# Two-layer hybrid model: RWKV, LRU, retention, forgetting attention, cross-attention, MLP

A Trainium2 kernel in Tile, and a series of changes to it. Each change is traced through the code, then its result is given.

Each layer projects the normalised activations `hT` through four mixers, then runs an output projection, cross-attention over a 256-row memory, and an MLP. Dense products split every operand into a high and a low F32R part and accumulate three matmuls in PSUM. Intermediate results pass through DRAM tiles such as `pj`, `vf`, `cd` and `od`. Most stages are Python generators; `weave` and counted `next` calls decide the order in which their instructions are traced. The framework derives semaphores from that order, and SBUF and PSUM tiles share slots by tag (`wh`, `wl`, `x`, `g`, `h`, `xs`, `ps_u`, `ps_d`, `ps_r`), first written in code order.

## The inputs

The reference program's inputs, by name, type and shape:

~~~text
x: float32 [1, 1024, 1024]
mem: float32 [1, 256, 1024]
norm_mix_pre: float32 [2, 1024]
norm_mix_post: float32 [2, 1024]
norm_xa_pre: float32 [2, 1024]
norm_xa_post: float32 [2, 1024]
norm_mem: float32 [2, 1024]
norm_mlp_pre: float32 [2, 1024]
norm_mlp_post: float32 [2, 1024]
w_in: float32 [2, 1024, 3332]
w_out: float32 [2, 1024, 1024]
fox_f_bias: float32 [2, 4]
lru_conv_w: float32 [2, 4, 256]
lru_conv_b: float32 [2, 256]
lru_ra_w: float32 [2, 4, 64, 64]
lru_ra_b: float32 [2, 256]
lru_ri_w: float32 [2, 4, 64, 64]
lru_ri_b: float32 [2, 256]
lru_lambda: float32 [2, 256]
rwkv_mu: float32 [2, 1024]
rwkv_w0: float32 [2, 256]
rwkv_w2: float32 [2, 64, 256]
rwkv_a0: float32 [2, 256]
rwkv_a2: float32 [2, 64, 256]
rwkv_g2: float32 [2, 128, 256]
rwkv_k_k: float32 [2, 256]
rwkv_k_a: float32 [2, 256]
rwkv_r_k: float32 [2, 4, 64]
rwkv_gn_w: float32 [2, 256]
rwkv_gn_b: float32 [2, 256]
rwkv_v0: float32 [1, 256]
rwkv_v1: float32 [1, 256, 32]
rwkv_v2: float32 [1, 32, 256]
ret_gn_w: float32 [2, 256]
xa_wq: float32 [2, 1024, 1024]
xa_wk: float32 [2, 1024, 1024]
xa_wv: float32 [2, 1024, 1024]
xa_wo: float32 [2, 1024, 1024]
mlp_w1: float32 [2, 1024, 4096]
mlp_w2: float32 [2, 4096, 1024]
~~~

## The kernel

This version passes the check below. Parts that the changes do not touch are left out, as marked.

~~~python
from contextlib import ExitStack
import concourse.bass as bass
import concourse.tile as tile
from concourse import mybir
F32 = mybir.dt.float32
F32R = mybir.dt.float32r
BF16 = mybir.dt.bfloat16
AF = mybir.ActivationFunctionType
ALU = mybir.AluOpType
AX = mybir.AxisListType
PSUM = bass.MemoryType.PSUM
DRAM = bass.MemoryType.DRAM
D = 1024
S = 1024
MEM = 256
L = 2
G = 256
FF = 4096
EPS = 1e-6
GN_EPS = 64e-5
NT = S // 128
PP = {}
LAG = 2
N0, N1, LRU_N, RET0 = 3, 3, 3, 20
def _pp_layout():
    off = 0
    for name, n in (
        ("mu", 8), ("w0", 2), ("a0", 2), ("k_k", 2), ("k_a", 2), ("r_k", 2), ("v0", 2),
        ("conv_w", 8), ("conv_b", 2), ("ra_b", 2), ("ri_b", 2), ("lam", 2), ("ret_w", 2),
        ("gn_w", 4), ("gn_b", 4), ("f_b", 4),
    ):
        PP[name] = (off, n)
        off += n
    return off
NPP = _pp_layout()
def seq(*gens):
    for g in gens:
        yield from g
def alternate(*gens):
    gens = list(gens)
    while gens:
        gens = [g for g in gens if next(g, gens) is not gens]
        yield
class Kern:
    def __init__(self, ctx, tc, I, out):
# ... lines 46 to 49 left out
        pool = lambda name, **kw: ctx.enter_context(tc.tile_pool(name=name, **kw))
# ... lines 51 to 59 left out
    def nm(self, s):
        self.n += 1
        return f"{s}_{self.n}"
    def open_region(self, name):
# ... lines 64 to 66 left out
        self.reg = self.regctx.enter_context(self.tc.tile_pool(name=self.nm("reg" + name), bufs=1, reuse_waits="tile"))
    def slot(self, tag, shape=(128, 1024), dtype=F32, name="t"):
        return (self.reg if tag == "r" else self.big).tile(list(shape), dtype, name=self.nm(name), tag=tag, bufs=self.nb[tag])
    def psum(self, tag, shape=(128, 512), name="p"):
        full = self.ps.tile([128, 512], F32, name=self.nm(name), tag="ps_" + tag, bufs=self.npb[tag])
        n = 1
        for s in shape[1:]:
            n *= s
        ap = full[0:shape[0], 0:n]
        if len(shape) == 3:
            ap = ap.rearrange("p (a b) -> p a b", a=shape[1])
        elif len(shape) == 4:
            ap = ap.rearrange("p (a b c) -> p a b c", a=shape[1], b=shape[2])
        return ap
    def small(self, shape, tag, bufs=2):
        return self.sm.tile(list(shape), F32, name=self.nm(tag), tag=tag, bufs=bufs)
    def dram(self, shape, name):
        return self.dr.tile(list(shape), F32, name=self.nm(name), tag=self.nm("d" + name))
    def dma(self, out, in_):
        return self.nc.sync.dma_start(out, in_)
    def consts(self):
        nc = self.nc
        self.ident = self.cst.tile([128, 128], F32, name="ident")
        self.dma(self.ident, self.I["ident"])
        self.identb = self.cst.tile([128, 128], BF16, name="identb")
# ... lines 92 to 94 left out
        self.cmaskb = self.cst.tile([128, 128], BF16, name="cmaskb")
        nc.vector.tensor_copy(self.cmaskb, cm)
        self.neghalf = self.cst.tile([128, 16], F32, name="neghalf")
        nc.vector.memset(self.neghalf, -0.5)
        self.pp = self.cst.tile([128, L, NPP], F32, name="pp")
        self.dma(self.pp, self.I["pp"].rearrange("l p n -> p l n"))
        self.pd = self.cst.tile([128, L, 24], F32, name="pd")
        pp, pd = self.pp, self.pd
        def col(name):
            o, n = PP[name]
            return pp[:, :, o:o + n]
        for i, name in enumerate(("w0", "a0", "v0", "ra_b", "ri_b", "ret_w")):
            nc.vector.tensor_scalar(pd[:, :, 2 * i:2 * i + 2], col(name), 0.5, None, ALU.mult)
        nc.vector.tensor_scalar(pd[:, :, 12:14], col("k_a"), -1.0, 1.0, ALU.mult, ALU.add)
# ... lines 109 to 111 left out
        nc.scalar.activation(t, lam, AF.Abs)
        nc.scalar.activation(t, t, AF.Exp, scale=-1.0)
        nc.scalar.activation(t, t, AF.Ln, bias=1.0)
        m = self.small([128, L, 2], "lam1", 1)
# ... lines 116 to 118 left out
    def par(self, l, name, i, rows=slice(0, 128)):
        o, n = PP[name]
        return self.pp[rows, l, o + i:o + i + 1]
# ... lines 122 to 124 left out
    def split(self, h, lo, src):
        self.nc.scalar.copy(h, src)
        self.nc.vector.tensor_tensor(lo, src, h, ALU.subtract)
    def wunit(self, src, n=1024, tags=("wh", "wl")):
        raw = self.slot("wr", name="wraw")
        self.dma(raw[:, 0:n], src)
        h = self.slot(tags[0], dtype=F32R, name="wh")
        lo = self.slot(tags[1], dtype=F32R, name="wl")
        self.split(h[:, 0:n], lo[:, 0:n], raw[:, 0:n])
        return h, lo
    def mm3(self, ps, wh, wl, xh, xl, first, last):
        mm = self.nc.tensor.matmul
        mm(ps, wh, xl, start=first, stop=False)
        mm(ps, wh, xh, start=False, stop=False)
        mm(ps, wl, xh, start=False, stop=last)
    def dense_fm_y(self, units, hT, evac, ahead=3, paired=0):
        units = list(units)
        n = len(units) - paired
        ws = [self.wunit(u) for _, u in units[0:ahead]]
        for i, half in [(i, h) for i in range(n) for h in (0, 1)] + [(i, h) for h in (0, 1) for i in range(n, n + paired)]:
            if half == 0 and i + ahead < len(units):
                ws.append(self.wunit(units[i + ahead][1]))
            wh, wl = (w.rearrange("p (k c) -> p k c", k=8) for w in ws[i])
            ps = self.psum("d")
            for k in range(8):
                xh, xl = hT[half][k // 2]
                self.mm3(ps, wh[:, k], wl[:, k], xh[:, k % 2], xl[:, k % 2], k == 0, k == 7)
                if k < 7:
                    yield
            evac(units[i][0], half, ps)
            yield
    def mm3m(self, ps, xh, xl, wh, wl, first, last):
        mm = self.nc.tensor.matmul
        mm(ps, xl, wh, start=first, stop=False)
        mm(ps, xh, wh, start=False, stop=False)
        mm(ps, xh, wl, start=False, stop=last)
    def dense_fm(self, units, hT, evac, group=4, halves=(0, 1), ws=None):
        units = list(units)
        for g0 in range(0, len(units), group):
# ... lines 164 to 181 left out
    def gain(self, l, i):
        g = self.slot("g", name="gain")
        self.dma(g, self.I["gains"][l, i:i + 1, :].partition_broadcast(128))
        return g
    def new_hT(self, tag):
        r = []
        for half in range(2):
            r.append([
                tuple(self.slot(tag, (128, 2, 512), F32R, name="hT") for _ in range(2))
                for _ in range(4)
            ])
        return r
    def hT_half(self, tag):
        return [
            tuple(self.slot(tag, (128, 2, 512), F32R, name="hT") for _ in range(2))
            for _ in range(4)
        ]
    def scaled(self, x, g):
        nc = self.nc
        xs = self.slot("xs", name="xsn")
        ss = self.small([128, 1], "ssn", 3)
        nc.scalar.activation(xs, x, AF.Square, accum_out=ss)
        r = self.rstd(ss, D, EPS)
        nc.vector.scalar_tensor_tensor(xs, x, r, g, ALU.mult, ALU.mult)
        return xs
    def turn(self, xs, dst, c0, pst="u"):
        nc = self.nc
        for b in range(2):
# ... lines 210 to 213 left out
            for j in range(2):
                h, lo = dst(2 * b + j)
                self.split(h[:, :, c0:c0 + 128], lo[:, :, c0:c0 + 128], pt[:, 2 * j:2 * j + 2, :])
    def pre_norm(self, x, g, dst, c0):
        self.turn(self.scaled(x, g), dst, c0)
    def post_norm(self, ya, yb, x, g, pst="u"):
        nc = self.nc
        V = nc.vector
# ... lines 222 to 228 left out
        for y, sl in ((ya, slice(0, 512)), (yb, slice(512, 1024))):
            V.tensor_tensor(y, y, g[:, sl], ALU.mult)
            V.scalar_tensor_tensor(x[:, sl], y, r, x[:, sl], ALU.mult, ALU.add)
    def turn_late(self, late, dst, tag, pst="u"):
        xs, tt = late.pop(0)
        half, c0 = tt // 4, (tt % 4) * 128
        if tt % 4 == 0:
            dst[half] = self.hT_half(tag)
        self.turn(xs, lambda kp: dst[half][kp], c0, pst)
    def load_x(self, xd, tt):
        x = self.slot("x", name="x")
        self.dma(x, xd[tt])
        return x
    def out_proj(self, w, src, gpost, gpre, xin, xout, tw, tag, dst):
        ws = [[], []]
        def weights(n):
            for kp in range(4):
                u = self.wunit(w[n, kp], tags=("wh", "wl") if n == 0 else (tw, tw))
                ws[n].append(tuple(t.rearrange("p (k c) -> p k c", k=2) for t in u))
        weights(0)
        gp = gn = None
        late = []
        for half in range(2):
            ops, y0 = [], []
            for n in range(2):
                for j in range(4):
                    tt = 4 * half + j
                    if n == 0:
# ... lines 257 to 261 left out
                        self.split(mh, ml, raw)
                        ops.append((mh, ml))
                    elif ws[1] == []:
                        weights(1)
                        gp = self.gain(*gpost)
                        gn = self.gain(*gpre)
                    mh, ml = ops[j]
                    ps = self.psum("d" if n else "u")
                    for k in range(8):
                        wh, wl = ws[n][k // 2]
                        self.mm3m(ps, mh[:, k], ml[:, k], wh[:, k % 2], wl[:, k % 2], k == 0, k == 7)
                        if k < 7:
                            yield
                    if n == 0:
                        y0.append(ps)
                    else:
                        x = self.load_x(xin, tt)
                        self.post_norm(y0[j], ps, x, gp, "r")
                        self.dma(xout[tt], x)
                        late.append((self.scaled(x, gn), tt))
                    if len(late) > 2 or late and n == 0:
                        self.turn_late(late, dst, tag, "r")
                    yield
        while late:
            self.turn_late(late, dst, tag, "r")
    def first_norm(self):
        gn = self.gain(0, 0)
        xin = self.xd[0]
        dst = [None, None]
        for tt in range(NT):
            half, c0 = tt // 4, (tt % 4) * 128
            if tt % 4 == 0:
                dst[half] = self.hT_half("h")
            x = self.load_x(xin, tt)
            self.pre_norm(x, gn, lambda kp: dst[half][kp], c0)
        return dst
    def spill(self, dst, half, ps, st, scale=1.0):
        nc = self.nc
        if half == 0:
            st[0] = self.slot("xs", name="spl")
        nc.scalar.activation(st[0][:, 512 * half:512 * half + 512], ps, AF.Copy, scale=scale)
        if half == 1:
            self.dma(dst, st[0])
    def w_in_fm(self, l, units, hT, dsts, scale=1.0):
        nc = self.nc
        W = self.I["w_fm"]
        def evac(m, half, ps):
            st = self.slot("xs", (128, 512), name="spl")
            nc.scalar.activation(st, ps, AF.Copy, scale=scale)
            self.dma(dsts[m][:, 512 * half:512 * half + 512], st)
        yield from self.dense_fm_y([(i, W[l, m]) for i, m in enumerate(units)], hT, evac)
    def w_in_tm(self, hT, w, dst):
        nc = self.nc
        ws = [self.wunit(w[kp]) for kp in range(4)]
        ws = [tuple(t.rearrange("p (k c) -> p k c", k=2) for t in u) for u in ws]
        for tt in range(NT):
            half, c0 = tt // 4, (tt % 4) * 128
            ps = self.psum("d")
            for k in range(8):
                xh, xl = hT[half][k // 2]
                wh, wl = ws[k // 2]
                self.mm3m(ps, xh[:, k % 2, c0:c0 + 128], xl[:, k % 2, c0:c0 + 128], wh[:, k % 2], wl[:, k % 2],
                          k == 0, k == 7)
                if k < 7:
                    yield
            st = self.slot("xs", (128, 512), name="spt")
            nc.scalar.copy(st, ps)
            self.dma(dst[tt], st)
            yield
    def w_in_vf(self, l, hT, dst):
        nc = self.nc
        W = self.I["w_vf"]
        ws = []
        for k0, n in ((0, 3), (3, 3), (6, 2)):
            h, lo = self.wunit(W[l, :, k0 * 260:(k0 + n) * 260], n * 260)
            for j in range(n):
                ws.append((h[:, j * 260:(j + 1) * 260], lo[:, j * 260:(j + 1) * 260]))
        for tt in range(NT):
            half, c0 = tt // 4, (tt % 4) * 128
            ps = self.psum("d", (128, 260))
            for k in range(8):
                xh, xl = hT[half][k // 2]
                wh, wl = ws[k]
                self.mm3m(ps, xh[:, k % 2, c0:c0 + 128], xl[:, k % 2, c0:c0 + 128], wh, wl, k == 0, k == 7)
                if k % 2:
                    yield
            st = self.slot("xs", (128, 260), name="spt")
            nc.scalar.copy(st, ps)
            self.dma(dst[tt], st)
            yield
    def q(self, shape=(128, 2, 256), name="rq", dtype=F32):
        return self.reg.tile(list(shape), dtype, name=self.nm(name), tag="q", bufs=32)
    def rwkv_setup(self, l, proj, vout, vfirst, mixd):
        st = dict(l=l, proj=proj, vout=vout, vfirst=vfirst, mixd=mixd)
        halo = self.small([128, 8, 1], f"halo{l}", 1)
        self.nc.vector.memset(halo, 0.0)
        M = self.small([128, 2, 64], "M", 2)
        self.nc.vector.memset(M, 0.0)
        c = self.q((128, 512), "rwc")
        self.dma(c, self.I["rwkc"][:, 0:512])
        sc = self.q((128, 288), "rws")
        self.dma(sc, self.I["rwkc"][:, 512:800])
        w = self.q((128, 512), "rww")
        self.dma(w, self.I["rw_w"][l, :, 0:512])
        st.update(halo=halo, M=M, msk=c[:, 0:128], bon=c[:, 128:256],
                  sel=c[0:4, 256:512].rearrange("p (a b) -> p a b", a=2), scm=sc[:, 0:256], m16=sc[:, 256:288],
                  w2a2=w[:, 0:256], g2=w[:, 256:512])
        if l > 0:
            v = self.q((128, 320), "rwv")
            self.dma(v, self.I["rw_w"][l, :, 512:832])
            st.update(v1=v[:, 0:64].rearrange("p (a b) -> p a b", a=2), v2=v[0:32, 64:320])
        return st
    def rwkv_prep(self, st, qr, o):
        nc = self.nc
        V, A, P, T = nc.vector, nc.scalar, nc.gpsimd, nc.tensor
# ... lines 377 to 381 left out
        R = self.q
        BON = st["bon"]
        o["qr"] = qr
        def shifted(i, E):
# ... lines 386 to 389 left out
            for ct in range(2):
                A.activation(d[:, ct], raw[:, ct], AF.Copy, scale=self.pd[:, l, 16 + 2 * i + ct:17 + 2 * i + ct])
                A.activation(raw[:, ct], raw[:, ct], AF.Copy, scale=self.par(l, "mu", 2 * i + ct))
            E.tensor_tensor(d[:, :, 1:256], d[:, :, 1:256], raw[:, :, 0:255], ALU.add)
            hl = halo[:, 2 * i:2 * i + 2, :]
# ... lines 395 to 399 left out
        A.activation(wg[0:64, 0], wg[0:64, 0], AF.Tanh)
        A.activation(wg[:, 1], wg[:, 1], AF.Tanh, scale=0.5)
        V.tensor_scalar(wg[:, 1], wg[:, 1], 0.5, 0.5, ALU.mult, ALU.add)
        k = shifted(1, V)
# ... lines 404 to 407 left out
        for ct in range(2):
            T.matmul(pu[:, ct], st["w2a2"][0:64, ct * 128:ct * 128 + 128], wg[0:64, 0], start=True, stop=True)
            A.activation(ld[:, ct], pu[:, ct], AF.Tanh, bias=self.half(l, "w0", ct), scale=0.5)
        c1 = -0.5 * float(2.718281828459045 ** -0.5)
        V.tensor_scalar(c2(ld), c2(ld), c1, c1, ALU.mult, ALU.add)
# ... lines 413 to 415 left out
        A.activation(c2(Pt), c2(cum), AF.Exp)
        A.activation(c2(cum), c2(cum), AF.Exp, scale=-1.0)
        Pinv = cum
        pend = self.small([128, 2, 4], "pend", 3)
# ... lines 420 to 424 left out
        for ct in range(2):
            T.matmul(pu[:, ct], st["w2a2"][64:128, ct * 128:ct * 128 + 128], wg[64:128, 0], start=True, stop=True)
            A.activation(a[:, ct], pu[:, ct], AF.Tanh, bias=self.half(l, "a0", ct), scale=0.5)
        V.tensor_scalar(c2(a), c2(a), 0.5, 0.5, ALU.mult, ALU.add)
        yield
# ... lines 430 to 466 left out
        AR = [R((128, 4, 2, 64), name="AR") for _ in range(2)]
        BK = [R((128, 4, 2, 64), name="BK") for _ in range(2)]
# ... lines 469 to 501 left out
        X = [R((128, 4, 128), name="X") for _ in range(2)]
# ... lines 503 to 541 left out
    def rwkv_solve(self, st, o):
        nc = self.nc
        V, A, P, T = nc.vector, nc.scalar, nc.gpsimd, nc.tensor
        R = self.q
        Aa, td, qr = o["Aa"], o["td"], o["qr"]
        B = R((32, 2, 16, 16), name="Tb")
# ... lines 548 to 550 left out
        W = [R((128, 2, 2, 2, 64), name="W") for _ in range(2)]
# ... lines 552 to 650 left out
    def rwkv_chain(self, st, o):
        nc = self.nc
        V, A, P, T = nc.vector, nc.scalar, nc.gpsimd, nc.tensor
        AR, Ar, X, Rs, W, AkV, pend = (o[n] for n in ("AR", "Ar", "X", "Rs", "W", "AkV", "pend"))
        M = st["M"]
        heads = [(ct, h, slice(64 * h, 64 * h + 64)) for ct in range(2) for h in range(2)]
        for c in range(4):
# ... lines 658 to 661 left out
            MP = self.small([128, 2, 64], "MP", 1)
            P.tensor_tensor(MP, M, pend[:, :, c:c + 1].to_broadcast([128, 2, 64]), ALU.mult)
            Z = self.small([128, 2, 64], "Z", 2)
# ... lines 665 to 683 left out
            M = st["M"] = Mn
            yield
    def rwkv_out(self, st, o):
        nc = self.nc
        V, A, P, T = nc.vector, nc.scalar, nc.gpsimd, nc.tensor
        l, qr = st["l"], o["qr"]
        c2 = lambda ap: ap.rearrange("p a b -> p (a b)")
        Y = o["AkV"]
# ... lines 692 to 717 left out
    def lru(self, l, proj, mixd):
        nc = self.nc
        V, A, P, T = nc.vector, nc.scalar, nc.gpsimd, nc.tensor
        wt = self.small([128, 2, 2, 64], "lrw", 1)
        self.dma(wt.rearrange("p a b c -> p (a b c)"), self.I["lru_w"][l])
        for ct in range(2):
            xb = self.slot("x", name="lxb")
            self.dma(xb, proj[ct])
            xc = self.slot("x", name="lxc")
            th = self.slot("g", name="lth")
            ti = self.slot("g", name="lti")
            cw = lambda j: self.par(l, "conv_w", 2 * j + ct)
            V.tensor_scalar(xc, xb, cw(3), self.par(l, "conv_b", ct), ALU.mult, ALU.add)
            for j in range(3):
                s = 3 - j
                V.scalar_tensor_tensor(xc[:, s:S], xb[:, 0:S - s], cw(j), xc[:, s:S], ALU.mult, ALU.add)
                yield
            yb = xb
            self.dma(yb, proj[2 + ct])
            for half in range(2):
                sl = slice(512 * half, 512 * half + 512)
                for gate, dst, b in ((0, th, "ra_b"), (1, ti, "ri_b")):
                    pg = self.psum("u")
                    for h in range(2):
                        rs = slice(64 * h, 64 * h + 64)
                        T.matmul(pg[rs], wt[rs, gate, ct], xc[rs, sl], start=True, stop=True)
                    A.activation(dst[:, sl], pg, AF.Tanh, bias=self.half(l, b, ct), scale=0.5)
                    yield
            m2 = self.pd[:, l, 14 + ct:15 + ct]
            A.activation(th, th, AF.Tanh, bias=m2, scale=m2)
            V.scalar_tensor_tensor(ti, ti, 1.0, xc, ALU.add, ALU.mult)
            yield
            rc = xc
            yield
            V.tensor_scalar(rc, th, 1.0, None, ALU.add)
            for qd in range(4):
                V.reciprocal(rc[:, 256 * qd:256 * qd + 256], rc[:, 256 * qd:256 * qd + 256])
            A.activation(th, th, AF.Sqrt)
            yield
            P.tensor_tensor(th, th, rc, ALU.mult)
            P.tensor_tensor(ti, ti, th, ALU.mult)
            yield
            V.tensor_scalar(rc, rc, 2.0, -1.0, ALU.mult, ALU.add)
            hs = th
            yield
            V.tensor_tensor_scan(hs, rc, ti, 0.0, ALU.mult, ALU.add)
            gq = ti
            yield
            A.activation(gq, yb, AF.Square)
            V.tensor_scalar(gq, gq, 0.044715, 1.0, ALU.mult, ALU.add)
            P.tensor_tensor(gq, gq, yb, ALU.mult)
            yield
            A.activation(gq, gq, AF.Tanh, scale=0.7978845608028654)
            yield
            V.scalar_tensor_tensor(gq, gq, 1.0, yb, ALU.add, ALU.mult)
            V.scalar_tensor_tensor(hs, hs, 0.5, gq, ALU.mult, ALU.mult)
            self.dma(mixd[1][ct], hs)
            yield
    def ret(self, l, tmq, tmv, mixd):
        nc = self.nc
        V, A, P, T = nc.vector, nc.scalar, nc.gpsimd, nc.tensor
        H = lambda shape=(128, 512), name="re": self.q(shape, name)
# ... lines 780 to 793 left out
        def rotate(tt):
# ... lines 795 to 807 left out
            P.tensor_tensor(hd(kz), hd(x[:, 256:512]), zeta.unsqueeze(2).to_broadcast([128, 4, 64]), ALU.mult)
            A.activation(sg, g, AF.Tanh, scale=0.5)
            V.scalar_tensor_tensor(sg, sg, 1.0, g, ALU.add, ALU.mult)
            pt = self.psum("r", (128, 4, 128))
# ... lines 812 to 849 left out
        def finish(tt, x, vg, xc, xs, qk):
            if tt % 4 == 0:
                out[0] = [H((128, 512), name="ost") for _ in range(2)]
            ost = out[0]
            y, sg = xs[:, 256:512], xc[:, 256:512]
            ss = self.small([128, 4], "ress", 2)
            V.tensor_reduce(ss, hd(xs[:, 0:256]), AX.X, ALU.add)
            r = self.rstd(ss, 64, EPS, 4, "t")
            V.tensor_tensor(hd(y), hd(y), r.unsqueeze(2).to_broadcast([128, 4, 64]), ALU.mult)
            P.tensor_tensor(y, y, sg, ALU.mult)
            py = self.psum("r", (128, 2, 128))
            for ct in range(2):
                T.transpose(py[:, ct], y[:, 128 * ct:128 * ct + 128], self.ident)
                A.activation(ost[ct][:, (tt % 4) * 128:(tt % 4) * 128 + 128], py[:, ct], AF.Copy,
                             scale=self.half(l, "ret_w", ct))
            if tt % 4 == 3:
                t0 = 512 * (tt // 4)
                for ct in range(2):
                    self.dma(mixd[3][ct][:, t0:t0 + 512], ost[ct])
        st = {}
        for tt in range(NT + 2):
            if tt < NT:
                st[tt] = rotate(tt)
                yield
            if 0 <= tt - 1 < NT:
                yield from retain(tt - 1, *st[tt - 1])
            if tt >= 2:
                finish(tt - 2, *st.pop(tt - 2))
                yield
    def fox_gates(self, l, vfd):
        nc = self.nc
        V, A, P, T = nc.vector, nc.scalar, nc.gpsimd, nc.tensor
        f = self.small([128, 8, 4], "fz", 1)
        for tt in range(NT):
            self.dma(f[:, tt], vfd[tt][:, 256:260])
        o, _ = PP["f_b"]
        V.tensor_tensor(f, f, self.pp[:, l, o:o + 4].unsqueeze(1).to_broadcast([128, 8, 4]), ALU.add)
        e = self.small([128, 8, 4], "fe", 1)
        A.activation(e, f, AF.Abs)
        A.activation(e, e, AF.Exp, scale=-1.0)
        A.activation(e, e, AF.Ln, bias=1.0)
        V.tensor_scalar(f, f, 0.0, None, ALU.min)
        V.tensor_tensor(f, f, e, ALU.subtract)
        lf = self.slot("x", (4, 1024), name="lf")
        for b in range(2):
            pf = self.psum("u", (4, 512))
            for j in range(4):
                T.transpose(pf[:, 128 * j:128 * j + 128], f[:, 4 * b + j], self.ident)
            A.copy(lf[:, 512 * b:512 * b + 512], pf)
        one = self.small([4, 1], "fone", 1)
        P.memset(one, 1.0)
        cum = self.slot("x", (4, 1024), name="cum")
        V.tensor_tensor_scan(cum, one.to_broadcast([4, 1024]), lf, 0.0, ALU.mult, ALU.add)
        c2 = [self.slot("g", (4, 1024), F32R, name="cs") for _ in range(2)]
        self.split(c2[0], c2[1], cum)
        cd = [self.dram([4, 1024], "cd") for _ in range(2)]
        for i in range(2):
            self.dma(cd[i], c2[i].bitcast(F32))
        return cd
    def fox(self, l, qkd, vfd, cd, mixd):
        nc = self.nc
        V, A, P, T = nc.vector, nc.scalar, nc.gpsimd, nc.tensor
        n = [0]
        def H(shape=(128, 1024), dtype=F32, name="fo"):
            n[0] += 1
            return self.slot("xgxg"[n[0] - 16] if 16 <= n[0] < 20 else "h", shape, dtype, name=name)
        f32 = lambda ap: ap.bitcast(F32)
        vt = []
        for k0 in (0, 3, 6):
            v = H((128, 3, 4, 65))
            P.memset(v, 1.0)
            for j in range(min(3, NT - k0)):
                self.dma(v[:, j, :, 0:64], vfd[k0 + j][:, 0:256].rearrange("p (h d) -> p h d", h=4))
            vt.append(v)
        def load(h):
            ct, rows = h // 2, slice(64 * (h % 2), 64 * (h % 2) + 64)
# ... lines 926 to 942 left out
            for i in range(2):
                self.dma(f32(q2[65 + i:66 + i]), cd[i][h:h + 1])
                self.dma(f32(k2[67 + i:68 + i]), cd[i][h:h + 1])
            qk[h] = q1, q2, k1, k2
            yield
        def row_max(h, b):
            q1, q2, k1, k2 = qk[h]
            mc = self.small([128, 4], "fmc", 3)
            for j in range(4):
# ... lines 952 to 954 left out
                for bb in range(b + 1):
# ... lines 956 to 961 left out
                    if last:
                        T.matmul(ps[:, n - 128:n], self.identb, self.cmaskb, start=False, stop=True)
                    V.tensor_reduce(mc[:, j:j + 1] if b == 0 else mx[:, bb:bb + 1], ps, AX.X, ALU.max, negate=True)
                if b == 1:
                    V.tensor_tensor(mc[:, j:j + 1], mx[:, 0:1], mx[:, 1:2], ALU.min)
# ... lines 967 to 974 left out
        def values(ct, b):
            ot = self.q((128, 4, 2, 64), name="fot")
            for hh in range(2):
                h = 2 * ct + hh
                q1, q2, k1, k2 = qk[h]
                pT = []
                for kt in range(4 * b + 4):
                    pT.append(self.q((128, 512), name="fpt"))
                    q0 = max(0, 128 * kt - 512 * b)
                    ps = self.psum("u", (128, 512))
                    diag = kt >= 4 * b
                    ks, qs = slice(128 * kt, 128 * kt + 128), slice(512 * b + q0, 512 * b + 512)
                    T.matmul(ps[:, q0:512], k1[:, ks], q1[:, qs], start=True, stop=False)
                    T.matmul(ps[:, q0:512], k2[0:97, ks], q2[0:97, qs], start=False, stop=not diag)
                    if diag:
                        T.matmul(ps[:, q0:q0 + 128], self.cmaskb, self.identb, start=False, stop=True)
                    A.activation(pT[-1][:, q0:512], ps[:, q0:512], AF.Exp)
                    yield
                po = self.psum("u", (128, 4, 65))
                for j in range(4):
                    last = 4 * b + j
                    for kt in range(last + 1):
                        if kt % 4 == 3:
                            yield
                        T.matmul(po[:, j], pT[kt][:, 128 * j:128 * j + 128], vt[kt // 3][:, kt % 3, h],
                                 start=kt == 0, stop=kt == last)
                ri = self.small([128, 4, 1], "fri", 2)
                V.reciprocal(ri, po[:, :, 64:65])
                V.tensor_tensor(ot[:, :, hh], po[:, :, 0:64], ri.to_broadcast([128, 4, 64]), ALU.mult)
            py = self.psum("u", (128, 4, 128))
            for j in range(4):
                T.transpose(py[:, j], ot[:, j].rearrange("p a b -> p (a b)"), self.ident)
            ost = self.q((128, 512), name="fost")
            A.copy(ost, py.rearrange("p a b -> p (a b)"))
            self.dma(mixd[0][ct][:, 512 * b:512 * b + 512], ost)
# ... lines 1010 to 1019 left out
    def mem_kv(self, l, kd, vd):
        nc = self.nc
        V, A, P, T = nc.vector, nc.scalar, nc.gpsimd, nc.tensor
        gm = self.slot("xs", name="gain")
        self.dma(gm, self.I["gains"][l, 6:7, :].partition_broadcast(128))
        mT = [tuple(self.slot(tag, (128, 4, 256), F32R, name="mT") for tag in "xg") for _ in range(2)]
        for mt in range(2):
            x = self.slot("wr", name="mem")
            self.dma(x, self.I["mem"][128 * mt:128 * mt + 128])
            self.pre_norm(x, gm, lambda kp: tuple(t[:, 2 * (kp % 2):2 * (kp % 2) + 2, :] for t in mT[kp // 2]),
                          128 * mt)
        yield
        ws = [self.wunit(self.I["xa_wk"][l, m]) for m in range(3)]
        for m in range(8):
            if m + 3 < 8:
                ws.append(self.wunit(self.I["xa_wk"][l, m + 3]))
            wh, wl = (w.rearrange("p (k c) -> p k c", k=8) for w in ws[m])
            ps = self.psum("d", (128, 256))
            for k in range(8):
                xh, xl = mT[k // 4]
                self.mm3(ps, wh[:, k], wl[:, k], xh[:, k % 4], xl[:, k % 4], k == 0, k == 7)
                if k % 2:
                    yield
            st = self.slot("xs", (128, 256), name="kst")
            A.copy(st, ps)
            self.dma(kd[m // 4][:, m % 4], st)
        for n in range(2):
            ws = [self.wunit(self.I["xa_wv"][l, n, kp]) for kp in range(4)]
            ws = [tuple(t.rearrange("p (k c) -> p k c", k=2) for t in u) for u in ws]
            for mt in range(2):
                ps = self.psum("d")
                for k in range(8):
                    xh, xl = mT[k // 4]
                    wh, wl = ws[k // 2]
                    sl = slice(128 * mt, 128 * mt + 128)
                    self.mm3m(ps, xh[:, k % 4, sl], xl[:, k % 4, sl], wh[:, k % 2], wl[:, k % 2], k == 0, k == 7)
                    yield
                st = self.slot("xs", (128, 512), name="vst")
                A.copy(st, ps)
                self.dma(vd[mt][:, 512 * n:512 * n + 512], st)
    def xattn(self, l, hT, kv, od, after):
        nc = self.nc
        V, A, P, T = nc.vector, nc.scalar, nc.gpsimd, nc.tensor
        q = [None] * 4
        def evac(m, half, ps):
            h = m // 2
            if q[h] is None:
                q[h] = [[self.slot("h", (128, 2, 512), F32R, name="xq") for _ in range(2)] for _ in range(2)]
            qh, ql = (t[:, m % 2] for t in q[h][half])
            A.activation(qh, ps, AF.Copy, scale=1.0 / 16)
            V.scalar_tensor_tensor(ql, ps, 1.0 / 16, qh, ALU.mult, ALU.subtract)
        def memory(h):
# ... lines 1072 to 1103 left out
        def values(h, half, m, ph, pl):
            for j in range(2):
                ps = self.psum("r")
                c = slice(128 * j, 128 * j + 128)
                for mt in range(2):
                    self.mm3(ps, m[0][:, 1, mt, c], m[1][:, 1, mt, c], ph[:, mt], pl[:, mt], mt == 0, mt == 1)
                st = self.slot("xs", (128, 512), name="xo")
                A.copy(st, ps)
                self.dma(od[h][j][:, 512 * half:512 * half + 512], st)
        units = [(m, self.I["xa_wq"][l, m]) for m in range(8)]
        fill = self.dense_fm_y(units, hT, evac, paired=2)
        for _ in range(32):
            next(fill)
        m = [memory(0)] + [None] * 3
        steps = [(h, half, tp) for h in range(4) for half in range(2) for tp in range(2)]
        p, pT = {}, {}
        for k in range(len(steps) + 2):
            n = 8 if k < 8 or k >= 12 else 4
            if k < len(steps):
                h, half, tp = steps[k]
                p[k] = scores(h, half, tp, m[h])
                if k % 4 == 1 and h < 3:
                    m[h + 1] = memory(h + 1)
            for _ in range(n // 2):
                next(fill, None)
            if 1 <= k <= len(steps):
                h, half, tp = steps[k - 1]
                if tp == 0:
                    pT[h, half] = [self.slot("h", (128, 2, 512), F32R, name="xpT") for _ in range(2)]
                turn(tp, p.pop(k - 1), *pT[h, half])
            if k >= 2 and steps[k - 2][2] == 1:
                h, half, tp = steps[k - 2]
                values(h, half, m[h], *pT.pop((h, half)))
            if k == 15:
                for _ in fill:
                    pass
                fill = after
            for _ in range(n - n // 2):
                next(fill, None)
    def mlp(self, l, hT, gpost, gpre, xin, xout, last):
        nc = self.nc
        V, A, P, T = nc.vector, nc.scalar, nc.gpsimd, nc.tensor
        acc = [self.slot("r", name="acc") for _ in range(NT)]
        nblk = FF // 512
        dst, late = [None, None], []
        for b in range(nblk):
            hid = [None] * 4
            def evac(m, half, ps):
                if half == 0:
                    hid[m] = tuple(self.slot("r", dtype=F32R, name="hid") for _ in range(2))
                hh, ll = hid[m]
                sl = slice(512 * half, 512 * half + 512)
                t = self.slot("xs", (128, 2, 512), name="hr")
                A.activation(t[:, 0], ps, AF.Relu)
                V.scalar_tensor_tensor(t[:, 1], ps, 0.0, t[:, 0], ALU.max, ALU.mult)
                self.split(hh[:, sl], ll[:, sl], t[:, 1])
            self.dense_fm([(m, self.I["mlp_w1"][l, 4 * b + m]) for m in range(4)], hT, evac)
            ws = [self.wunit(self.I["mlp_w2"][l, 4 * b + m]) for m in range(4)]
            if b == nblk - 1:
                gp = self.gain(*gpost)
                gn = None if last else self.gain(*gpre)
            for tt in range(NT):
                half, c0 = tt // 4, (tt % 4) * 128
                for n in range(2):
                    ps = self.psum("d")
                    cs = slice(512 * n, 512 * n + 512)
                    for m in range(4):
                        hh, ll = hid[m]
                        wh, wl = ws[m]
                        sl = slice(128 * tt, 128 * tt + 128)
                        self.mm3m(ps, hh[:, sl], ll[:, sl], wh[:, cs], wl[:, cs], m == 0, m == 3)
                    if b == 0:
                        A.copy(acc[tt][:, cs], ps)
                    else:
                        V.tensor_tensor(acc[tt][:, cs], ps, acc[tt][:, cs], ALU.add)
                if b == nblk - 1:
                    x = self.load_x(xin, tt)
                    self.post_norm(acc[tt][:, 0:512], acc[tt][:, 512:1024], x, gp)
                    self.dma(xout[tt], x)
                    if not last:
                        late.append((self.scaled(x, gn), tt))
                        if tt >= LAG:
                            self.turn_late(late, dst, "h")
        while late:
            self.turn_late(late, dst, "h")
        return dst
    def run(self, nl=L, upto=99):
        I = self.I
        tiles = lambda ap: [ap[128 * t:128 * t + 128] for t in range(NT)]
        self.consts()
        self.xd = [tiles(I["x"])] + [[self.dram([128, D], "x") for _ in range(NT)] for _ in range(3 * L - 1)]
        self.xd.append(tiles(self.out))
        self.open_region("k")
        hT = self.first_norm()
        vfirst = None
        for l in range(nl):
            hT = self.layer(l, hT, vfirst)
            vfirst = self.vout
        self.regctx.close()
    def layer(self, l, hT, vfirst):
        I = self.I
        last = l == L - 1
        pj = [self.dram([128, S], "pj") for _ in range(16)]
        mixd = [self.dram([2, 128, S], "mx") for _ in range(4)]
        tq = [self.dram([128, 512], "tq") for _ in range(NT)]
        tv = [self.dram([128, 512], "tv") for _ in range(NT)]
        vf = [self.dram([128, 260], "vf") for _ in range(NT)]
        vout = [self.dram([128, S], "vo") for _ in range(2)]
        self.vout = vout
        self.open_region("m")
        def weave(chains, fill, n):
            chains = [c for c in chains]
            while chains:
                chains = [c for c in chains if next(c, self) is not self]
                for _ in range(n):
                    next(fill, None)
        def dense():
            yield from self.w_in_fm(l, range(12, 16), hT, pj[12:16])
            lru = self.lru(l, pj[12:16], mixd)
            for g in (self.w_in_fm(l, range(8, 10), hT, pj[8:10], 0.125), self.w_in_fm(l, range(10, 12), hT, pj[10:12]),
                      self.w_in_vf(l, hT, vf)):
                for i, _ in enumerate(g):
                    if i % LRU_N == 0:
                        next(lru, None)
                    yield
            for _ in lru:
                yield
            cd = self.fox_gates(l, vf)
            mem = self.mem_kv(l, *kv)
            next(mem)
            yield
            yield from self.w_in_tm(hT, I["w_ret"][l, 1], tv)
            for i, _ in enumerate(self.w_in_tm(hT, I["w_ret"][l, 0], tq)):
                tm[0] = i
                yield
            for x in self.fox(l, pj[8:12], vf, cd, mixd):
                yield
                if x == "kv":
                    yield from mem
        def ret():
            while tm[0] < RET0:
                yield
            yield from self.ret(l, tq, tv, mixd)
        tm = [0]
        kv = [self.dram([128, 4, 256], "kd") for _ in range(2)], [self.dram([128, D], "vd") for _ in range(2)]
        order = (6, 7, 2, 3, 0, 1, 4, 5)
        first = self.w_in_fm(l, order, hT, [pj[m] for m in order])
        for i in range(16 * 5):
            next(first)
        st = self.rwkv_setup(l, pj, vout, vfirst, mixd)
        fill = seq(first, dense())
        oq = [{} for _ in range(4)]
        weave([seq(self.rwkv_prep(st, 0, oq[0]), self.rwkv_solve(st, oq[0]))], fill, N0)
        for i in range(4):
            ch = [seq(self.rwkv_chain(st, oq[i]), self.rwkv_out(st, oq[i]))]
            if i < 3:
                ch.append(seq(self.rwkv_prep(st, i + 1, oq[i + 1]), self.rwkv_solve(st, oq[i + 1])))
            else:
                ch.append(ret())
            weave(ch, fill, N1)
        for _ in fill:
            pass
        self.open_region("a")
        x = self.xd[3 * l:3 * l + 4]
        od = [self.dram([2, 128, S], "xo") for _ in range(4)]
        hT = [None, None]
        for _ in self.out_proj(I["w_out"][l], mixd, (l, 1), (l, 2), x[0], x[1], "h", "r", hT):
            pass
        hO = [None, None]
        after = self.out_proj(I["xa_wo"][l], od, (l, 3), (l, 4), x[1], x[2], "r", "h", hO)
        self.xattn(l, hT, kv, od, after)
        for _ in after:
            pass
        hT = hO
        return self.mlp(l, hT, (l, 5), None if last else (l + 1, 0), x[2], x[3], last)
def _host(inp):
    import numpy as np
    f = np.float32
    g = {k: np.asarray(v) for k, v in inp.items()}
    A = {}
    A["x"] = np.ascontiguousarray(g["x"][0])
    A["mem"] = np.ascontiguousarray(g["mem"][0])
    A["gains"] = np.stack([g["norm_mix_pre"], g["norm_mix_post"], g["norm_xa_pre"], g["norm_xa_post"],
                           g["norm_mlp_pre"], g["norm_mlp_post"], g["norm_mem"]], axis=1)
# ... lines 1288 to 1297 left out
    F, LR, RW, RE = 0, 772, 1284, 2308
    A["w_fm"] = stat(np.concatenate([w[:, :, RW:RW + 1024], w[:, :, 0:512], w[:, :, LR:LR + 512]], axis=2))
    vf = w[:, :, 512:772]
    A["w_vf"] = np.ascontiguousarray(vf.reshape(L, 8, 128, 260).transpose(0, 2, 1, 3)).reshape(L, 128, 2080)
    A["w_ret"] = mov(w[:, :, RE:RE + 1024])
    A["w_out"] = mov(g["w_out"])
    A["xa_wo"] = mov(g["xa_wo"])
# ... lines 1305 to 1316 left out
    lw = np.zeros((L, 128, 2, 2, 64), f)
    for i, nme in enumerate(("lru_ra_w", "lru_ri_w")):
        for h in range(4):
            ct, o = h // 2, 64 * (h % 2)
# ... lines 1321 to 1376 left out
def kernel(**inputs):
# ... lines 1378 to 1382 left out
    aps = {k: nc.dram_tensor("in_" + k, v.shape, F32, kind="ExternalInput").ap() for k, v in arrays.items()}
    out = nc.dram_tensor("out", (S, D), F32, kind="ExternalOutput").ap()
# ... lines 1385 to 1389 left out
~~~

## The check

Each version is built for the chip and then run in the instruction-level simulator with its race detector on. The run must end, and the outputs must be finite and agree with the reference within bounds. A version can fail by a data race (a PSUM bank conflict among them), a semaphore race, a deadlock, NaN or inf, wrong values, a read of memory that it has not written, or a refusal by the build. The simulator fills memory that was never written with NaN and refuses most reads of bytes that still belong to an earlier tile. Tile gives a tile its slot at its first write; tiles of one tag take their slots in the order in which the code first writes them, while other ready work may be reordered; a deadlock over slots is found when the kernel is built.

## Change 1, to the kernel above

~~~diff
--- before.py
+++ after.py
@@ -1,4 +1,5 @@
 from contextlib import ExitStack
+from itertools import islice
 import concourse.bass as bass
 import concourse.tile as tile
 from concourse import mybir
@@ -22,6 +23,7 @@
 PP = {}
 LAG = 2
 N0, N1, LRU_N, RET0 = 3, 3, 3, 20
+SIDE = 6
 def _pp_layout():
     off = 0
     for name, n in (
@@ -302,18 +304,21 @@
         nc.scalar.activation(st[0][:, 512 * half:512 * half + 512], ps, AF.Copy, scale=scale)
         if half == 1:
             self.dma(dst, st[0])
-    def w_in_fm(self, l, units, hT, dsts, scale=1.0):
+    def w_in_fm(self, l, units, hT, dsts):
         nc = self.nc
         W = self.I["w_fm"]
         def evac(m, half, ps):
             st = self.slot("xs", (128, 512), name="spl")
-            nc.scalar.activation(st, ps, AF.Copy, scale=scale)
+            nc.scalar.activation(st, ps, AF.Copy, scale=0.125 if m in (8, 9) else 1.0)
             self.dma(dsts[m][:, 512 * half:512 * half + 512], st)
-        yield from self.dense_fm_y([(i, W[l, m]) for i, m in enumerate(units)], hT, evac)
-    def w_in_tm(self, hT, w, dst):
-        nc = self.nc
-        ws = [self.wunit(w[kp]) for kp in range(4)]
-        ws = [tuple(t.rearrange("p (k c) -> p k c", k=2) for t in u) for u in ws]
+        yield from self.dense_fm_y([(m, W[l, m]) for m in units], hT, evac)
+    def w_in_tm(self, hT, w, dst, ahead):
+        nc = self.nc
+        ws = []
+        for kp in range(4):
+            ws.append(tuple(t.rearrange("p (k c) -> p k c", k=2) for t in self.wunit(w[kp])))
+            if kp < ahead:
+                yield
         for tt in range(NT):
             half, c0 = tt // 4, (tt % 4) * 128
             ps = self.psum("d")
@@ -336,6 +341,7 @@
             h, lo = self.wunit(W[l, :, k0 * 260:(k0 + n) * 260], n * 260)
             for j in range(n):
                 ws.append((h[:, j * 260:(j + 1) * 260], lo[:, j * 260:(j + 1) * 260]))
+        yield
         for tt in range(NT):
             half, c0 = tt // 4, (tt % 4) * 128
             ps = self.psum("d", (128, 260))
@@ -876,7 +882,7 @@
             if tt >= 2:
                 finish(tt - 2, *st.pop(tt - 2))
                 yield
-    def fox_gates(self, l, vfd):
+    def fox_gates(self, l, vfd, cd):
         nc = self.nc
         V, A, P, T = nc.vector, nc.scalar, nc.gpsimd, nc.tensor
         f = self.small([128, 8, 4], "fz", 1)
@@ -890,22 +896,24 @@
         A.activation(e, e, AF.Ln, bias=1.0)
         V.tensor_scalar(f, f, 0.0, None, ALU.min)
         V.tensor_tensor(f, f, e, ALU.subtract)
+        yield
+        yield
         lf = self.slot("x", (4, 1024), name="lf")
         for b in range(2):
             pf = self.psum("u", (4, 512))
             for j in range(4):
                 T.transpose(pf[:, 128 * j:128 * j + 128], f[:, 4 * b + j], self.ident)
             A.copy(lf[:, 512 * b:512 * b + 512], pf)
+        yield
         one = self.small([4, 1], "fone", 1)
         P.memset(one, 1.0)
         cum = self.slot("x", (4, 1024), name="cum")
         V.tensor_tensor_scan(cum, one.to_broadcast([4, 1024]), lf, 0.0, ALU.mult, ALU.add)
         c2 = [self.slot("g", (4, 1024), F32R, name="cs") for _ in range(2)]
         self.split(c2[0], c2[1], cum)
-        cd = [self.dram([4, 1024], "cd") for _ in range(2)]
         for i in range(2):
             self.dma(cd[i], c2[i].bitcast(F32))
-        return cd
+        yield
     def fox(self, l, qkd, vfd, cd, mixd):
         nc = self.nc
         V, A, P, T = nc.vector, nc.scalar, nc.gpsimd, nc.tensor
@@ -1217,24 +1225,35 @@
                 chains = [c for c in chains if next(c, self) is not self]
                 for _ in range(n):
                     next(fill, None)
-        def dense():
-            yield from self.w_in_fm(l, range(12, 16), hT, pj[12:16])
+        def dense(done):
             lru = self.lru(l, pj[12:16], mixd)
-            for g in (self.w_in_fm(l, range(8, 10), hT, pj[8:10], 0.125), self.w_in_fm(l, range(10, 12), hT, pj[10:12]),
-                      self.w_in_vf(l, hT, vf)):
-                for i, _ in enumerate(g):
-                    if i % LRU_N == 0:
-                        next(lru, None)
-                    yield
-            for _ in lru:
+            vfg = self.w_in_vf(l, hT, vf)
+            for i, _ in enumerate(first, done + 1):
+                if i > 16 * 12 and i % LRU_N == 0:
+                    next(lru, None)
+                if i == 16 * 16 - 8:
+                    next(vfg)
                 yield
-            cd = self.fox_gates(l, vf)
+            tvg, tqg = (self.w_in_tm(hT, I["w_ret"][l, i], t, n) for i, t, n in ((1, tv, 2), (0, tq, 1)))
+            for i, _ in enumerate(vfg):
+                if i % LRU_N == 0:
+                    next(lru, None)
+                if i in (26, 32):
+                    next(tvg)
+                yield
+            cd = [self.dram([4, 1024], "cd") for _ in range(2)]
             mem = self.mem_kv(l, *kv)
-            next(mem)
-            yield
-            yield from self.w_in_tm(hT, I["w_ret"][l, 1], tv)
-            for i, _ in enumerate(self.w_in_tm(hT, I["w_ret"][l, 0], tq)):
+            side = seq(lru, self.fox_gates(l, vf, cd), islice(mem, 1))
+            for i, _ in enumerate(tvg):
+                if i % SIDE == 0:
+                    next(side, None)
+                if i == 56:
+                    next(tqg)
+                yield
+            for i, _ in enumerate(tqg):
                 tm[0] = i
+                if i % SIDE == 0:
+                    next(side, None)
                 yield
             for x in self.fox(l, pj[8:12], vf, cd, mixd):
                 yield
@@ -1246,12 +1265,11 @@
             yield from self.ret(l, tq, tv, mixd)
         tm = [0]
         kv = [self.dram([128, 4, 256], "kd") for _ in range(2)], [self.dram([128, D], "vd") for _ in range(2)]
-        order = (6, 7, 2, 3, 0, 1, 4, 5)
-        first = self.w_in_fm(l, order, hT, [pj[m] for m in order])
+        first = self.w_in_fm(l, (6, 7, 2, 3, 0, 1, 4, 5, 12, 13, 14, 15, 8, 9, 10, 11), hT, pj)
         for i in range(16 * 5):
             next(first)
         st = self.rwkv_setup(l, pj, vout, vfirst, mixd)
-        fill = seq(first, dense())
+        fill = dense(16 * 5)
         oq = [{} for _ in range(4)]
         weave([seq(self.rwkv_prep(st, 0, oq[0]), self.rwkv_solve(st, oq[0]))], fill, N0)
         for i in range(4):
~~~

The change folds the feature-major projections into one w_in_fm generator, starts weight loads for w_in_vf and w_in_tm early, and steps lru, fox_gates and mem_kv's first part through side. Two things are to be checked: whether lru and fox read pj and cd only after their writes are traced, and whether the early wunit calls claim wh and wl slots that earlier-traced readers release.

`first` yields 16 times per unit, 256 in all, and 80 are taken before `dense(16 * 5)`, so `enumerate(first, done + 1)` numbers its yields. Units 12 to 15 stand ninth to twelfth, and yield 192 follows their last `evac`. `lru` is first stepped at i = 195, behind all four writes. It gets 21 steps there and 14 in the 40 steps of `vfg`, against 32 yields, so `side` begins at `fox_gates`. That takes four steps, at i = 0, 6, 12 and 18 of `tvg`, with `vf` complete. `cd` and `pj[8:12]` are therefore written ahead of `fox`.

At yield 248 only unit 11, the last of `first`, has readers to come, and `vfg` adds three units. At steps 26 and 32 `tvg` adds two to those three; at step 56 `tqg` adds one to the four of `tvg`. Each early step traces only `wunit` calls. The older units' remaining matmuls read `hT` and weights claimed earlier, their `psum("d")` and `xs` tiles come ahead of the newer units' in code order, and ready work may go ahead of a waiting claim. No release waits for a newer claim, so every slot comes free.

Verdict: it passes the check.

Result: the version passed the check.

## Change 2, to the kernel above

~~~diff
--- before.py
+++ after.py
@@ -281,9 +281,9 @@
                         late.append((self.scaled(x, gn), tt))
                     if len(late) > 2 or late and n == 0:
                         self.turn_late(late, dst, tag, "r")
-                    yield
         while late:
             self.turn_late(late, dst, tag, "r")
+        return dst
     def first_norm(self):
         gn = self.gain(0, 0)
         xin = self.xd[0]
~~~

The change removes the yield that ends each output tile in out_proj, and makes the generator return dst. Two things are to be checked: whether out_proj, now covering more work per step inside xattn, still reads each half of od after values has written it, and whether the PSUM tiles kept in y0 leave slots for the psum calls that xattn interleaves with them.

Without the last `yield`, `out_proj` yields seven times per tile, for k = 0 to 6. `dense_fm_y` gives 16 × 8 = 128 yields, and `xattn` has taken 32 + 64 + 16 + 16 by the end of k = 13, so the drain at k = 15 is empty and `after` starts there. `values` for (3, 0) precedes it, so half 0 of `od` is written. Before `values` for (3, 1) at k = 17, `after` takes 4 + 8 + 4 = 16 steps. Half 0 spans 8 tiles, 56 yields, so no tile of half 1 has begun.

All `scores` calls are traced by k = 15. The one `turn` left, at k = 16, follows eight steps: two "u" tiles are claimed, of the four that each half keeps in `y0`. That `turn` fills half of each `(128, 2, 512)` tile of its pair, one bank's worth. `values` takes `psum("r")`, and `out_proj` first passes "r" in the n == 1 tiles of half 0, behind 28 yields, while `xattn` takes 20. The returned `dst` is discarded by `next(fill, None)` and the `for` loops.

Verdict: it passes the check.

Result: the version passed the check.

## Change 3, to the kernel above

~~~diff
--- before.py
+++ after.py
@@ -1134,10 +1134,6 @@
             if k >= 2 and steps[k - 2][2] == 1:
                 h, half, tp = steps[k - 2]
                 values(h, half, m[h], *pT.pop((h, half)))
-            if k == 15:
-                for _ in fill:
-                    pass
-                fill = after
             for _ in range(n - n // 2):
                 next(fill, None)
     def mlp(self, l, hT, gpost, gpre, xin, xout, last):
~~~

The change deletes the block in xattn that drains fill at k == 15 and replaces it with after, leaving after to the loop in layer. Two things are to be checked: whether the counted next(fill, None) calls trace every unit of dense_fm_y before scores reads the q tiles it fills, and whether out_proj, run wholly after xattn, still fills hO from a complete od.

`dense_fm_y` runs 8 units in 2 halves at 8 yields each, 128 in all, and `paired=2` puts half 0 of units 6 and 7 before their half 1. `xattn` takes 32, then 8 per k below 8, 4 for k = 8 to 11 and 8 from k = 12. `scores` stands ahead of the `next` calls of its own k. On entering k = 0, 4 and 8, 32, 64 and 96 yields are taken, so `q[0]`, `q[1]` and `q[2]` are written. At k = 12 it is 112, covering half 0 of `q[3]`; at k = 14 it is 128, covering half 1. The deleted drain met a generator with nothing left.

`values` for (3, 1) is called at k = 17, the last trip of `range(len(steps) + 2)`. `after` is a generator, and none of its body runs until `for _ in after: pass` in `layer`. Every store into `od` is traced before every load, and the readers of the `q` and `pT` tiles in `h` are traced before `hT_half` claims its slots. `turn_late` sets both entries of `dst`, which is `hO`, and `while late` empties the rest before `mlp` reads it.

Verdict: it passes the check.

Result: the version passed the check.

## Change 4, on top of change 1

~~~diff
--- before.py
+++ after.py
@@ -896,24 +896,22 @@
         A.activation(e, e, AF.Ln, bias=1.0)
         V.tensor_scalar(f, f, 0.0, None, ALU.min)
         V.tensor_tensor(f, f, e, ALU.subtract)
-        yield
-        yield
         lf = self.slot("x", (4, 1024), name="lf")
         for b in range(2):
             pf = self.psum("u", (4, 512))
             for j in range(4):
                 T.transpose(pf[:, 128 * j:128 * j + 128], f[:, 4 * b + j], self.ident)
             A.copy(lf[:, 512 * b:512 * b + 512], pf)
-        yield
         one = self.small([4, 1], "fone", 1)
         P.memset(one, 1.0)
         cum = self.slot("x", (4, 1024), name="cum")
         V.tensor_tensor_scan(cum, one.to_broadcast([4, 1024]), lf, 0.0, ALU.mult, ALU.add)
         c2 = [self.slot("g", (4, 1024), F32R, name="cs") for _ in range(2)]
         self.split(c2[0], c2[1], cum)
+        cd = [self.dram([4, 1024], "cd") for _ in range(2)]
         for i in range(2):
             self.dma(cd[i], c2[i].bitcast(F32))
-        yield
+        return cd
     def fox(self, l, qkd, vfd, cd, mixd):
         nc = self.nc
         V, A, P, T = nc.vector, nc.scalar, nc.gpsimd, nc.tensor
~~~

The change removes the yields from fox_gates, making it a plain function that allocates and returns its own cd, while dense still passes it to seq. Two things are to be checked: whether the cd tiles that fox loads are those fox_gates writes, and whether fox_gates, run when side is built, claims x and g slots in an order compatible with lru.

`fox_gates` now contains no `yield`, so its call among the arguments of `seq` runs the whole body at once. Inside it, `cd = [self.dram([4, 1024], "cd") for _ in range(2)]` rebinds the parameter, and `dram` makes a new tile on each call, so these are two fresh tiles. `self.dma(cd[i], c2[i].bitcast(F32))` stores into that pair. `return cd` hands the pair to `seq`, which walks the list and yields its two items; `dense` keeps its own name `cd` bound to the earlier pair.

`self.fox(l, pj[8:12], vf, cd, mixd)` receives that earlier pair. Its first printed access is the load `self.dma(f32(q2[65 + i:66 + i]), cd[i][h:h + 1])`, 1024 elements that were never written. The simulator supplies NaN; a chip would feed whatever those HBM bytes hold into `q2` and `k2`.

`lru` had 35 steps against 32 yields before `side` is built, and `vfg` has ended. `lf`, `cum` and the two `cs` tiles thus claim `x` and `g` behind `lru` and ahead of the `mT` tiles, so no circle forms there. The build completes, and the unwritten `cd` is what breaks.

Verdict: it produces NaN or inf.

Result: the version produced NaN or inf.

~~~text
NonfiniteError: cd_643_2996 has 1024 nan elements, 100%
~~~
